# A change to a kernel

A Trainium2 kernel in raw Bass. Each change is traced through the code before it is run; then its result is given, and at the end why.

## The inputs

From the reference program:

~~~python
D_MODEL = 1024
BATCH = 1
SEQ = 512
DEPTH = 1
DEC_BATCH = 8
DEC_SEQ = 4
PAST_LEN = 4096
PAGE_SIZE = 128
MIX_WIDTH = D_MODEL
GROUP_W = MIX_WIDTH // 4
D_FF = 2816
NORM_EPS = 1e-6
A_CONV = 3
A_COLS = 3 * GROUP_W
B_CONV = 31
B_LN_EPS = 1e-5
B_COLS = 2 * GROUP_W
C_HEAD = 64
C_HEADS = GROUP_W // C_HEAD
C_DECAY_LORA = 32
C_A_LORA = 32
C_V_LORA = 16
C_G_LORA = 64
C_GN_EPS = 64e-5
C_COLS = 3 * GROUP_W + C_DECAY_LORA + C_A_LORA + C_G_LORA
POOL_WINDOWS = (2, 4, 8, 16)
POOL_GROUPS = len(POOL_WINDOWS)
POOL_GW = GROUP_W // POOL_GROUPS
POOL_BUF = max(POOL_WINDOWS) - 1
D_COLS = GROUP_W
IN_COLS = A_COLS + B_COLS + C_COLS + D_COLS
kernel_name = 'hymba_style_conv_rwkv7_pool_macaron_decoder_step'
~~~

The reference program's inputs, by name, type and shape:

~~~text
x_prompt: float32 [1, 512, 1024]
x_sample: float32 [8, 4, 1024]
state_conv_a: float32 [1, 8, 2, 256]
state_conv_b: float32 [1, 8, 30, 256]
state_shift_c: float32 [1, 8, 896]
state_wkv_c: float32 [1, 8, 4, 64, 64]
state_pool_d: float32 [1, 8, 15, 256]
ffn1_pre_g: float32 [1, 1024]
ffn1_post_g: float32 [1, 1024]
ffn1_w_gate: float32 [1, 1024, 2816]
ffn1_w_up: float32 [1, 1024, 2816]
ffn1_w_down: float32 [1, 2816, 1024]
mix_pre_g: float32 [1, 1024]
mix_post_g: float32 [1, 1024]
w_in: float32 [1, 1024, 2432]
w_out: float32 [1, 1024, 1024]
a_conv_w: float32 [1, 3, 256]
b_conv_w: float32 [1, 31, 256]
b_conv_b: float32 [1, 256]
b_ln_g: float32 [1, 256]
b_ln_b: float32 [1, 256]
c_mu: float32 [1, 896]
c_w0: float32 [1, 256]
c_w2: float32 [1, 32, 256]
c_a0: float32 [1, 256]
c_a2: float32 [1, 32, 256]
c_g2: float32 [1, 64, 256]
c_v0: float32 [0, 256]
c_v1: float32 [0, 256, 16]
c_v2: float32 [0, 16, 256]
c_k_k: float32 [1, 256]
c_k_a: float32 [1, 256]
c_r_k: float32 [1, 4, 64]
c_ln_g: float32 [1, 256]
c_ln_b: float32 [1, 256]
d_w: float32 [1, 4, 64, 64]
d_scale: float32 [1, 256]
ffn2_pre_g: float32 [1, 1024]
ffn2_post_g: float32 [1, 1024]
ffn2_w_gate: float32 [1, 1024, 2816]
ffn2_w_up: float32 [1, 1024, 2816]
ffn2_w_down: float32 [1, 2816, 1024]
~~~

## The kernel

This version passes the check below. Parts that the changes do not touch are left out, as marked.

~~~python
import numpy as np
from contextlib import ExitStack
import concourse.bass as bass
from concourse import mybir
F32 = mybir.dt.float32
F32R = mybir.dt.float32r
ALU = mybir.AluOpType
ACT = mybir.ActivationFunctionType
MUL, ADD, SUB = ALU.mult, ALU.add, ALU.subtract
P = 128
D = 1024
KD = D // P
NP_, NB, NT = 512, 8, 4
# ... lines 14 to 81 left out
def program(nc, a, o):
    with ExitStack() as ctx:
        sems = {}
        def S(name):
            if name not in sems:
                sems[name] = ctx.enter_context(nc.semaphore(name))
            return sems[name]
# ... lines 89 to 173 left out
        s0t = at("wkv", "s0t", [2, NB, C])
# ... lines 175 to 191 left out
        ps = ctx.enter_context(nc.psum_tensor("ps", [P, 8, 512], F32))
# ... lines 193 to 208 left out
        def load(sp, u0, i, s, src, k):
            sp.wait_ge(S("w_lo"), i * 4 + (u0 + s + 1))
            sp.dma_start(raw[:, s % RAW, 0:k, :].rearrange("p k n -> p (k n)"), src).then_inc(S(f"w_full{s % RAW}"), 16)
        def split_hi(act, u0, i, s, k, skip=0):
            loads = (u0 + s) // RAW + 1 - (SKIP % RAW == s % RAW and u0 + s > SKIP)
            act.wait_ge(S(f"w_full{s % RAW}"), i * 32 + 16 * loads)
            act.wait_ge(S("unit_done"), i * 4 + (u0 + s + 1))
            act.activation(wh[:, s % 4, 0:k, :], raw[:, s % RAW, 0:k, :], ACT.Copy
                           ).then_inc(S("w_hi"), 1 + skip)
        def split_lo(dve, u0, i, s, k, skip=0):
            dve.wait_ge(S("w_hi"), i * 4 + (u0 + s + 1))
            dve.tensor_tensor(wl[:, s % 4, 0:k, :], raw[:, s % RAW, 0:k, :], wh[:, s % 4, 0:k, :].bitcast(F32), SUB
                              ).then_inc(S("w_lo"), 1 + skip)
        def split_ready(pe, u0, i, s):
            pe.wait_ge(S("w_lo"), i * 4 + (u0 + s + 1 + RAW))
        def unit_done(eng, u0, i, s):
            eng.wait_ge(S("unit_done"), i * 4 + (u0 + s + 1 + SPL))
        def product(pe, out, s, order, right_h, right_l, before=None, opens=True, closes=True, parts=(0, 1)):
# ... lines 227 to 419 left out
        def last_units_pe(pe, n, u0, first, order, right_h, right_l, free):
            for d in range(4, KD):
                split_ready(pe, u0, 0, first + d)
# ... lines 423 to 581 left out
        def ffn_sp(sp, q, u0, begun=0):
            u = u0
# ... lines 584 to 592 left out
        def ffn_pe(pe, q, u0, n):
            u, dn = u0, 0
# ... lines 595 to 678 left out
        def ffn_act(act, q, u0, n):
            u = u0
# ... lines 681 to 716 left out
        def ffn_dve(dve, q, u0, n):
            u = u0
# ... lines 719 to 729 left out
                if q and g == 0:
                    split_lo(dve, u + 4, 0, 0, KD)
                    hidden_dve(dve, q, u, 0, f0, 0)
                    for s in range(1, 2 * nf - 4):
                        split_lo(dve, u + 4, s // 4, s % 4, KD)
                        if s % 2:
                            hidden_dve(dve, q, u, s // 4, f0, 1 + s % 4 // 2)
                else:
                    hidden_dve(dve, q, u, 0, f0, 0)
                    with dve.Fori(0, nf // 2 - 1) as i:
                        for s in range(4):
                            split_lo(dve, u + 4, i, s, KD)
                            if s % 2:
                                hidden_dve(dve, q, u, i, f0, 1 + s // 2)
                u += 2 * nf
                for s in range(KD):
                    split_lo(dve, u, 0, s, nf)
                    if s == 1:
                        hidden_dve(dve, q, u - 2 * nf, 0, f0, nf - 1)
                    if s >= 2 and (g < 2 or s < 5):
                        down_dve(dve, q, u, g, s - 2, n)
                    if g == 2 and s == 6:
                        down_dve(dve, q, u, g, 3, n)
                u += KD
            squares_dve(dve, n, 3)
            def leave_half(h, d):
                if h:
                    unit_done(dve, u - KD, 0, d)
                else:
                    dve.wait_ge(S("half_done"), 4 * (n // 2) + d - 3)
                dve.wait_ge(S(f"d_out{q}"), 4 + KD + d + 1)
                c = part_of(h)
                dve.tensor_tensor(f[:, d, c], ps[:, 2 * (d - 4) + h, 0:H], f[:, d, c], ADD).then_inc(S("f_half"), 1)
            if n == 5:
                final_dve(dve, leave_half)
            else:
                hand_over_dve(dve, n, u, leave_half)
        def in_pair(m):
            return m if m < 4 else m % 2
        OUT_D, OUT_A = 5, 4
        OUT0 = NIN + 1
        def in_out(eng, m):
            eng.wait_ge(S("in_dve"), m + 1)
        def steps(t, at_, pad):
            return t[..., at_:at_ + NB * (pad + NT)].rearrange("p (b c) -> p b c", c=pad + NT)[:, :, pad:]
        def comp(t):
            return t.rearrange("p (b c) -> p b c", c=NT)
        def pieces(dst, m, at_, pad):
            src = pair(in_pair(m))
            return ((dst[:, pad:pad + H], src[:, 0], rb[:, 0:H]), (dst[:, pad + H:pad + NP_], src[:, 1, 0:HP], rb[:, H:NP_]),
                    (steps(dst, at_, pad), comp(src[:, 1, HP:H]), comp(rb[:, NP_:N])))
        class Chain:
            def __init__(self, eng, name):
                self.eng, self.name, self.n = eng, name, 0
            def __call__(self, ins):
                self.n += 1
                ins.then_inc(S(self.name), 1)
                self.eng.wait_ge(S(self.name), self.n)
        def mixer_sp(sp):
            for m in range(NIN):
                load(sp, MIX0, 0, m, a["w_in"][m], KD)
# ... lines 791 to 796 stand in the diff
                    in_out(sp, DD1)
                    ds_ = db[:, :, 527:].rearrange("p i (b c) -> p i b c", c=19)
                    for i in range(2):
                        sp.dma_start(o["o_d"][:, i, 0:15], db[:, i, 512:527]).then_inc(S("out_d"), 16)
                        sp.dma_start(o["o_d"][:, i, 15:].rearrange("p (b c) -> p b c", c=15), ds_[:, i, :, 4:]).then_inc(S("out_d"), 16)
            for m in range(4):
                load(sp, MIX0, 0, OUT0 + m, a["w_out"][m], KD)
            sp.wait_ge(S("au"), 2)
            us = ub[:, :, 514:].rearrange("p i (b c) -> p i b c", c=6)
# ... lines 806 to 812 stand in the diff
                sp.dma_start(o["o_b"][:, i, 0:30], zb[:, i, 512:542]).then_inc(S("out"), 16)
                sp.dma_start(o["o_b"][:, i, 30:].rearrange("p (b c) -> p b c", c=30), zs[:, i, :, 4:]).then_inc(S("out"), 16)
            for m in range(4, KD):
                load(sp, MIX0, 0, OUT0 + m, a["w_out"][m], KD)
            sp.wait_ge(S("c_s"), NC_)
            sp.dma_start(o["o_sp"], sfin[:]).then_inc(S("out"), 16)
            sp.wait_ge(S("q10"), 2)
            sp.dma_start(o["o_ss"], s0t[:]).then_inc(S("out"), 16)
        def tap(eng, k, p):
            w = par[:, PCOL["bw"] + 2 * k + p:PCOL["bw"] + 2 * k + p + 1]
            z1 = zb[:, p, k:k + NP_]
            y1 = yb[:, p, 0:NP_]
            if k == 0:
                return eng.tensor_scalar(y1, z1, w, par_("bb", p), MUL, ADD)
            return eng.scalar_tensor_tensor(y1, z1, w, y1, MUL, ADD)
        wide = tmp2[:, 1, 0:NB // 2 * NT * CONVB].rearrange("p (b t k) -> p b t k", b=NB // 2, k=CONVB)
        def windows(eng, n):
            if n >= 8:
                return eng.tensor_scalar(yb[:, n - 8, DT], yb[:, n - 8, DT], par_("bb", n - 8), None, ADD)
            n, what = divmod(n, 2)
            p, h = divmod(n, 2)
            if what == 0:
                z = zb[:, p, 542:].rearrange("p (b c) -> p b c", c=34)[:, 4 * h:4 * h + 4, 0:NT]
                over = bass.AP(z.tensor, z.offset, [list(d) for d in z.ap] + [[1, CONVB]])
                w = par[:, PCOL["bw"] + p:PCOL["bw"] + 2 * CONVB:2].unsqueeze(1).unsqueeze(1)
                return eng.tensor_tensor(wide, over, w.to_broadcast([P, NB // 2, NT, CONVB]), MUL)
            return eng.tensor_reduce(comp(yb[:, p, DT])[:, 4 * h:4 * h + 4], wide, mybir.AxisListType.X, ADD)
        def mixer_pool(pool):
            pool.wait_ge(S("in_sta"), 16)
            pool.wait_ge(S("n_rb"), 5)
            pool.wait_ge(S("h_x_new"), 2 * KD)
            z = lambda name, k, c: stap[:, SCOL[name]:SCOL[name] + 2 * NB * c].rearrange("p (i b c) -> p i b c", i=2, c=c)[:, k]
            pool.memset(pc[:, :, 0:1], 0.0)
            pool.tensor_copy(pc[:, :, 513:].rearrange("p i (b c) -> p i b c", c=5)[:, :, :, 0],
                             stap[:, 0:7 * NB].rearrange("p (i b) -> p i b", b=NB)).then_inc(S("pads"), 1)
            pool.memset(ub[:, :, 0:2], 0.0)
            pool.memset(zb[:, :, 0:30], 0.0)
            for i in range(2):
                pool.tensor_copy(ub[:, i, 514:].rearrange("p (b c) -> p b c", c=6)[:, :, 0:2], z("u", i, 2))
                last = pool.tensor_copy(zb[:, i, 542:].rearrange("p (b c) -> p b c", c=34)[:, :, 0:30], z("z", i, 30))
            last.then_inc(S("pads"), 1)
            in_out(pool, V1)
            s3 = so[:, 0:7 * (1 + NB)].rearrange("p (i c) -> p i c", i=7)
            pool.tensor_copy(s3[:, :, 0:1], pc[:, :, 512:513])
            pool.tensor_copy(s3[:, :, 1:], pc[:, :, 513:].rearrange("p i (b c) -> p i b c", c=5)[:, :, :, 4]).then_inc(S("so"), 1)
            pool.wait_ge(S("xm"), 7)
            pool.wait_ge(S("so"), 1)
            pool.memset(db[:, :, 0:15], 0.0)
            for i in range(2):
                last = pool.tensor_copy(db[:, i, 527:].rearrange("p (b c) -> p b c", c=19)[:, :, 0:15], z("d", i, 15))
            last.then_inc(S("pads"), 1)
            in_out(pool, DD1)
            pool.wait_ge(S("lora"), 6)
            pool.wait_ge(S("pads"), 3)
            pool.tensor_tensor(d1[:, :, 1:], db[:, :, 1:], db[:, :, :-1], ADD).then_inc(S("pool_d"), 1)
            pool.wait_ge(S("pool_d"), 1)
            pool.tensor_tensor(d2[:, :, 3:], d1[:, :, 3:], d1[:, :, 1:-2], ADD).then_inc(S("pool_d"), 1)
            pool.wait_ge(S("pool_d"), 2)
            pool.tensor_tensor(d1[:, 1, 7:], d2[:, 1, 7:], d2[:, 1, 3:-4], ADD).then_inc(S("pool_d"), 1)
            pool.wait_ge(S("pool_d"), 3)
            pool.tensor_tensor(d2[64:P, 1, 15:], d1[64:P, 1, 15:], d1[64:P, 1, 7:-8], ADD).then_inc(S("pool_d"), 1)
            do = Chain(pool, "pool_steps")
            pool.wait_ge(S("pool_d"), 4)
            pool.wait_ge(S("fac"), 2)
            pool.wait_ge(S("out_d"), OUT_D * 16)
            pool.wait_ge(S("out_a"), OUT_A * 16)
            in_out(pool, NIN - 1)
            do(pool.memset(sst[:], 0.0))
            for t in range(4):
                wkv_pool(pool, t, do)
        NSTAGE = 13
# ... lines 884 to 890 stand in the diff
                STAGES.append((t, s))
                if t < 3 and s in (8, 9):
# ... lines 893 to 899 stand in the diff
            step = BESIDE.get((t, s), "none")
            if step[0] in "qx":
                TURNS[0].append((step[0], int(step[1:])))
            if step in ("b_mean", "b_var"):
                TURNS[0].append(("b", 0 if step == "b_mean" else 1))
        TURNS[0].append(("b", 2))
        def side(name):
            return 1 if name in TURNS[1] else 0
        def bank(name, p):
            return ps[:, 2 * (1 - side(name)) + p]
        def left(pe, name, p):
            if name[0] == "r":
                pe.wait_ge(S(f"r{name[2]}"), 2 * name[1] + p + 1)
            elif name[0] == "q":
                pe.wait_ge(S(f"q{name[1]}"), p + 1)
            elif name[0] == "x":
                pe.wait_ge(S("q10"), name[1] + 1)
            else:
                pe.wait_ge(S(("b_cen", "b_dev", "b_norm")[name[1]]), (2, 1, 2)[name[1]])
        def freed(pe, name, p):
            turns = TURNS[side(name)]
            n = turns.index(name) - 1
            while n >= 0 and turns[n][0] == "x" and turns[n][1] != p:
                n -= 1
            if n >= 0:
                left(pe, turns[n], p)
        def freed_all(pe, k):
            for name in TURNS[1 - k][-2:]:
                for p in range(2):
                    left(pe, name, p)
        def wait_job(eng, t, s, p):
            eng.wait_ge(S("job"), 2 * STAGES.index((t, s)) + p + 1)
        hp = [slice(0, 64), slice(64, P)]
        HC = "p (h c) -> p h c"
        def span(t, c):
            return slice(P * t + C * c, P * t + C * c + C)
        def keys(of, rows, p, t, c):
            return of[p][rows, 2 * P * t + P * c:2 * P * t + P * c + P]
        def rows(c):
            return hp[1 - c]
        def cols(c):
            return slice(C * (1 - c), C * (1 - c) + C)
        def wkv_pe(pe, t, s):
            tok_ = slice(P * t, P * t + P)
            def job(p):
                freed(pe, ("r", t, s), p)
                return bank(("r", t, s), p)
            for p in range(2):
                if s == 0:
                    b = job(p)
                    for c in range(2):
                        pe.transpose(b[:, P * c:P * c + P], keys(hk, slice(0, P), p, t, c), ident)
                    last = pe.transpose(b[:, 2 * P:3 * P], v[:, p, tok_], ident)
                elif s == 1:
                    continue
                elif s == 2:
                    b = job(p)
                    pe.wait_ge(S("tt1"), t + 1)
                    for h in range(2):
                        for c in range(2):
                            last = pe.matmul(b[hp[c], C * h:C * h + C], tt_[hp[c], t % 2, p, 1, h], ident[hp[c], C * c:C * c + C],
                                             start=True, stop=True)
# ... lines 962 to 985 left out
                                             ar[hp[h], p, :, span(t, c)], start=True, stop=True)
                last.then_inc(S("job"), 2)
            if (t, s) == (0, 1):
                in_out(pe, NIN - 1)
                pe.wait_ge(S("d_out_y"), 2)
            if s == 4:
                if t >= 2:
                    pe.wait_ge(S("c_u"), 2 * (t - 2) + 2)
                for p in range(2):
                    pe.wait_ge(S("ak"), 2 * t + 2)
                    pe.wait_ge(S("r0"), 2 * t + p + 1)
                    for h in range(2):
                        k = P * p + C * h
                        for c in range(2):
                            last = pe.matmul(ps[rows(c), 4 + t % 2, k:k + C], akb[hp[c], p, h], bv[hp[c], t % 2, p, 2, C * h:C * h + C],
                                             start=k == 0, stop=t == 0, skip_group_check=True)
                if t == 0:
                    last.then_inc(S("c_injob"), 1)
        def chain_pe(pe, t, hop):
            if hop == "none":
                return
            k = t % 2
            if hop in ("in0", "in1"):
                c = int(hop[2])
                ch = 2 * t + c
                if ch:
                    pe.wait_ge(S("c_s"), ch)
                    for p in range(2):
                        last = pe.matmul(ps[rows(c), 4 + k, P * p:P * p + P], ar[:, p, 0, span(t, c)], sst[:, (ch - 1) % 2, p],
                                         start=False, stop=True, skip_group_check=True)
                    last.then_inc(S("c_injob"), 1)
                    pe.wait_ge(S("dg"), 2 * t + c)
                    for p in range(2):
                        pe.matmul(ps[:, 6, P * p:P * p + P], dg[:, p, c], sst[:, (ch - 1) % 2, p], start=p == 0, stop=False,
                                  skip_group_check=True)
                if c == 1:
                    out_pe(pe, t, 0)
            elif hop in ("u0", "u1"):
                c = int(hop[1])
                pe.wait_ge(S("c_in"), 2 * t + c + 1)
                for p in range(2):
                    pe.wait_ge(S("r12"), 2 * t + p + 1)
                    for h in range(2):
                        q = P * p + C * h
                        last = pe.matmul(ps[rows(c), 4 + k, 256 + q:256 + q + C], tf[rows(c), p, h],
                                         rhs[rows(c), p, C * h:C * h + C], start=True, stop=True)
                last.then_inc(S("c_ujob"), 1)
            elif hop in ("s0", "s1"):
                c = int(hop[1])
                ch = 2 * t + c
                pe.wait_ge(S("uv"), t + 1)
                pe.wait_ge(S("c_u"), ch + 1)
                for p in range(2):
                    last = pe.matmul(ps[:, 6, P * p:P * p + P], bv[:, k, p, c], uv[:, k, p, c], start=ch == 0 and p == 0, stop=True,
                                     skip_group_check=True)
                last.then_inc(S("c_sjob"), 1)
            else:
                out_pe(pe, t, 1)
        def out_pe(pe, t, c):
            ch, k = 2 * t + c, t % 2
            if c == 0 and t:
# ... lines 1047 to 1052 stand in the diff
                    pe.matmul(ps[:, 7, own], sst[:, (ch - 1) % 2, p], ar[:, p, 1, span(t, c)], start=p + c == 0, stop=False,
                              skip_group_check=True)
                for h in range(2):
                    last = pe.matmul(ps[hp[h], 7, own], uv[:, k, p, c, C * h:C * h + C], rbk[:, k, p, h, cols(c)],
                                     start=ch == 0 and p == 0, stop=True, skip_group_check=True)
            if c == 1:
                last.then_inc(S("c_yjob"), 1)
        def wkv_act(act, t, s):
            def done(p):
                wait_job(act, t, s, p)
                return bank(("r", t, s), p)
            for p in range(2):
                if s == 0:
                    act.activation(bv[:, t % 2, p].rearrange("p a b -> p (a b)"), done(p)[:, 0:3 * P], ACT.Copy).then_inc(S("r0"), 1)
                if s == 2:
                    act.activation(tt_[:, t % 2, p, 0], done(p)[:, 0:P].rearrange(HC, h=2), ACT.Copy).then_inc(S("r2"), 1)
                if s in (4, 6, 8, 10):
                    act.activation(tt_[:, t % 2, p].rearrange("p k h c -> p (k h c)"), done(p)[:, 0:2 * P], ACT.Copy).then_inc(S(f"r{s}"), 1)
                if s == 12:
                    act.activation(tf[:, p], done(p)[:, P:2 * P].rearrange(HC, h=2), ACT.Copy).then_inc(S("r12"), 1)
        yc = ar[:, :, 0, :]
        def chain_act(act, t, hop):
            k = t % 2
            two = "p (a b) -> p a b"
            if hop in ("in0", "in1"):
                c = int(hop[2])
                act.wait_ge(S("c_injob"), 2 * t + c + 1)
                act.activation(rhs[rows(c)], ps[rows(c), 4 + k, 0:256].rearrange(two, a=2), ACT.Copy).then_inc(S("c_in"), 1)
# ... lines 1081 to 1086 stand in the diff
                act.wait_ge(S("c_sjob"), ch + 1)
                act.wait_ge(S("pool_steps"), 1)
                for h in range(2):
                    dst = sst[hp[h], ch % 2, :, C * h:C * h + C] if ch < NC_ - 1 else sfin[hp[h]]
                    last = act.activation(dst, ps[hp[h], 6, 0:256].rearrange(two, a=2)[:, :, C * h:C * h + C], ACT.Copy)
                last.then_inc(S("c_s"), 1)
            if hop == "y":
                act.wait_ge(S("c_yjob"), t + 1)
                act.activation(yc[:, :, P * t:P * t + P], ps[:, 7, 0:256].rearrange(two, a=2), ACT.Copy).then_inc(S("y_out"), 1)
        def wkv_pool(pool, t, do):
            for s in range(NSTAGE):
                if s == 0:
                    pool.wait_ge(S("r0"), 2 * t + 2)
                    do(pool.tensor_copy(uv[0:64, t % 2, :, 0], bv[0:64, t % 2, :, 2]))
                    do(pool.tensor_copy(uv[64:P, t % 2, :, 1], bv[64:P, t % 2, :, 2]))
                    pool.sem_inc(S("uv"), 1)
                q_pool(pool, BESIDE.get((t, s), "none"), do)
            for c in range(2):
                if t or c:
                    if t:
                        pool.wait_ge(S("c_s"), 2 * t)
                    for p in range(2):
                        do(pool.tensor_scalar(dg[:, p, c], ident, pend[:, p, 2 * t + c:2 * t + c + 1], None, MUL))
                    pool.sem_inc(S("dg"), 1)
        def wkv_dve(dve, t, s, fill):
            def done(p):
                wait_job(dve, t, s, p)
                return bank(("r", t, s), p)
            def scores(u):
                return ps[:, 2:4].rearrange("p h (i c w k) -> p h i c w k", i=2, c=2, w=2)
            def own(u, c, kind):
                return scores(u)[hp[c if kind == "b" else 1 - c], :, :, c, 0]
            hik = "p i h k -> p h i k"
            strict = C_("mask", C).unsqueeze(1).unsqueeze(1)
            if s == 1:
                wait_job(dve, t, s, 1)
                for c in range(2):
                    dve.tensor_tensor(nib[hp[c], t % 2].rearrange(hik), own(t, c, "b"), strict[hp[c]].to_broadcast([64, 2, 2, C]), MUL
                                      ).then_inc(S("near"), 1)
                four = nib[:, t % 2].rearrange("p i h k -> p (i h) k")
                dve.wait_ge(S("near"), 3 * t + 2)
                dve.tensor_tensor(four, four, C_("idc", C).unsqueeze(1).to_broadcast([P, 4, C]), ADD).then_inc(S("near"), 1)
                dve.wait_ge(S("near"), 3 * t + 3)
                dve.tensor_tensor(tt_[:, t % 2, :, 1], nib[:, t % 2], C_("lev", C).unsqueeze(1).unsqueeze(1).to_broadcast([P, 2, 2, C]), MUL
                                  ).then_inc(S("tt1"), 1)
            elif s % 2:
                l = s // 2
                for p in range(2):
                    dve.tensor_tensor(xx[:, p], done(p)[:, 0:P].rearrange(HC, h=2),
                                      C_("lev", C, l * C).unsqueeze(1).to_broadcast([P, 2, C]), MUL).then_inc(S(f"r{s}"), 1)
            if (t, s) == (0, 1) or s == 11 and t < 3:
                u = t if s == 1 else t + 1
                for c in range(2):
                    r = hp[1 - c]
                    dve.tensor_tensor(akb[r].rearrange(hik), own(u, c, "k"), strict[r].to_broadcast([64, 2, 2, C]), MUL).then_inc(S("ak"), 1)
                upto = C_("mask", P, C).rearrange(HC, h=2).unsqueeze(1).to_broadcast([P, 2, 2, C])
                for h in range(2):
                    dve.tensor_tensor(rbk[:, u % 2, :, h].rearrange("p i (c k) -> p i c k", c=2), scores(u)[:, h, :, :, 1], upto, MUL
                                      ).then_inc(S("r1"), 1)
            if s % 2 and (s > 1 or t == 0):
                fill(FILL[(t, s)])
        DT = slice(NP_, N)
# ... lines 1149 to 1153 left out
        def q_pe(pe, step):
# ... lines 1155 to 1158 left out
            for p in range(2):
# ... lines 1160 to 1173 left out
                if step == "q3":
                    b = job(3, p)
                    pe.wait_ge(S("in_s0"), 16)
                    for h in range(2):
                        for n in range(NB):
                            own = slice(NP_ + NT * n, NP_ + NT * n + NT)
                            last = pe.matmul(b[hp[h], 0:2 * NS].rearrange("p (k t) -> p k t", k=2)[:, :, NT * n:NT * n + NT],
                                             s0t[hp[h], p, n], ar[hp[h], p, :, own], start=True, stop=True)
# ... lines 1182 to 1234 left out
            if step == "b_mean":
# ... lines 1236 to 1244 left out
                last.then_inc(S("b_mean"), 1)
            if step == "b_var":
# ... lines 1247 to 1253 left out
            if step == "b_root":
# ... lines 1255 to 1261 left out
        def q_act(act, step):
# ... lines 1263 to 1266 left out
            if step == "y0":
# ... lines 1268 to 1270 left out
            if step in ("y0", "y1", "y2", "y3"):
# ... lines 1272 to 1274 left out
            for p in range(2):
# ... lines 1276 to 1291 left out
                if step == "b_mean":
                    act.wait_ge(S("b_cen"), p + 1)
                    act.activation(tmp2[:, p], yb[:, p], ACT.Square).then_inc(S("b_sq"), 1)
            if step == "b_var":
# ... lines 1296 to 1312 left out
        def q_dve(dve, step):
            if step in ("y0", "y1", "y2", "y3"):
# ... lines 1315 to 1317 left out
            for p in range(2):
# ... lines 1319 to 1346 left out
                if step == ("x0", "x1")[p]:
                    wait_q(dve, 10, p)
                    for n in range(NB):
                        last = dve.scalar_tensor_tensor(s0t[:, p, n], s0t[:, p, n], pend[:, p, NC_ + n:NC_ + n + 1],
                                                        bank(("x", p), p)[:, C * n:C * n + C], MUL, ADD)
                    last.then_inc(S("q10"), 1)
            if step == "b_root":
# ... lines 1354 to 1358 left out
            if step == "b_mean":
                dve.wait_ge(S("b_mean"), 1)
                for p in range(2):
                    dve.scalar_tensor_tensor(halves(yb[:, p]), pair(1 - side(("b", 0))), -1.0 / G, halves(yb[:, p]), MUL, ADD).then_inc(S("b_cen"), 1)
            if step == "b_var":
# ... lines 1364 to 1371 left out
            k = Y_ORDER[n]
            dve.tensor_tensor(xl[:, k], y32[k], xh[:, k].bitcast(F32), SUB).then_inc(S("y_lo"), 1)
        def mixer_pe(pe):
            A, B = pair(2), pair(3)
            ramp_pe(pe, 1, MIX0)
            for m in range(4, NIN):
                split_ready(pe, MIX0, 0, m)
                in_out(pe, {4: 0, 5: 1}.get(m, m - 2))
                product(pe, pair(in_pair(m)), m % 4, range(KD), xh, xl).then_inc(S("unit_done"), 2 if m == NIN - 1 else 1)
                if m in (4, 5, 6):
                    rows = (slice(0, 32), slice(32, 64), slice(64, P))[m - 4]
                    in_out(pe, 3)
                    for p in range(2):
                        pe.wait_ge(S("lo2"), 1)
                        if m > 4:
                            pe.wait_ge(S("lora_out"), 2 * (m - 4) - 1 + p)
                        for n in range(2):
                            last = pe.matmul((A, B)[p][:, n], lora_w[rows, P * p:P * p + P],
                                             (lo if m == 5 else lo2)[rows, n * H:n * H + H], start=True, stop=True)
                        last.then_inc(S("lora"), 1)
                if m == 7:
                    pe.wait_ge(S("lora_out"), 5)
                    pe.wait_ge(S("kk_sq"), 2)
                    for p in range(2):
                        for t in range(5):
                            c = (p * 5 + t) * 2
                            last = pe.matmul(ps[:, 4, c:c + 2], kt[:, p, tok(t)], hsel, start=True, stop=True)
                    last.then_inc(S("kk_sum"), 1)
                if m == 8:
                    pe.wait_ge(S("kk_rec"), 1)
                    pe.wait_ge(S("lora_out"), 6)
                    for p in range(2):
                        spread_pe(pe, 4 + 2 * p, 5 + 2 * p, p).then_inc(S("kk_spread"), 1)
                if m == 10:
                    for p in range(2):
                        pe.wait_ge(S("kk"), p + 1)
                        pe.wait_ge(S("rk"), p + 1)
                        for n in range(2):
                            last = pe.matmul((A, B)[p][:, n], hb, bo[:, p, n * H:n * H + H], start=True, stop=True)
                        last.then_inc(S("bo_sum"), 1)
                if m == 17:
                    pe.wait_ge(S("bonus"), 2)
                    for p in range(2):
                        pe.wait_ge(S("diff"), p + 1)
                        for n in range(2):
                            last = pe.matmul((A, B)[p][:, n], dwbd[:, p], yd[:, p, n * H:n * H + H], start=True, stop=True)
                        last.then_inc(S("d_map"), 1)
            in_out(pe, NIN - 2)
            pe.wait_ge(S("fac"), 2)
            for t, s in STAGES:
                wkv_pe(pe, t, s)
                if t:
                    chain_pe(pe, t - 1, HOPS.get(s, "none"))
                q_pe(pe, BESIDE.get((t, s), "none"))
            ad, b_, late = Y_ORDER[:4], Y_ORDER[4:6], Y_ORDER[6:]
            def y_ready(j):
                pe.wait_ge(S("y_lo"), Y_ORDER.index(j) + 1)
            def part(m, order):
                product(pe, pair(m), (OUT0 + m) % 4, order, xh, xl, y_ready, opens=order[0] == Y_ORDER[0], closes=False)
            chain_pe(pe, 3, "in0")
            freed_all(pe, 0)
# ... lines 1433 to 1447 stand in the diff
            pe.wait_ge(S("y_out"), 4)
            pe.wait_ge(S("q9"), 2)
            for p in range(2):
                for n in range(2):
                    last = pe.matmul(pair(2 + p)[:, n], hb, yc[:, p, n * H:n * H + H], start=True, stop=True)
                last.then_inc(S("c_mean"), 1)
            part(1, ad[1:4])
            pe.wait_ge(S("c_sq"), 2)
            for p in range(2):
                for t in range(5):
                    c = (p * 5 + t) * 2
                    last = pe.matmul(ps[:, 4, c:c + 2], kt[:, p, tok(t)], hsel, start=True, stop=True)
            last.then_inc(S("c_sum"), 1)
            part(0, b_[0:1])
            pe.wait_ge(S("c_rec"), 1)
            for p in range(2):
                spread_pe(pe, 4 + 2 * p, 5 + 2 * p, p).then_inc(S("c_spread"), 1)
            part(0, b_[1:2])
            part(1, b_)
            for m in range(2):
                product(pe, pair(m), (OUT0 + m) % 4, late, xh, xl, y_ready, opens=False).then_inc(S("unit_done"), 1)
            for m in range(2, 4):
                split_ready(pe, MIX0, 0, OUT0 + m)
                product(pe, pair(m), (OUT0 + m) % 4, Y_ORDER, xh, xl).then_inc(S("unit_done"), 1)
            def out_free(m):
                pe.wait_ge(S("o_out"), m - 3)
            last_units_pe(pe, 3, MIX0, OUT0, Y_ORDER, xh, xl, out_free)
        def spread_pe(pe, big, small, p):
            for t in range(5):
                out, right = (ps[:, big, tok(t)], ident) if t < 4 else (ps[:, small, 0:NS], ident[:, P - NS:P])
                for h in range(2):
                    c = (p * 5 + t) * 2 + h
                    last = pe.matmul(out[C * h:C * h + C], st[:, 2, c:c + 1].to_broadcast([P, C]), right, start=True, stop=True)
            return last
        def mixer_act(act):
            for m in range(3, NIN + 2):
                if m == 3:
                    split_hi(act, MIX0, 0, 4, KD)
                    split_hi(act, MIX0, 0, 5, KD)
                if m >= 6:
                    split_hi(act, MIX0, 0, m if m < NIN else m + 1, KD, skip=m == NIN - 1)
                if m - 2 in (BG0, BG1):
                    in_out(act, m - 2)
                    act.activation(yb[:, m - 2 - BG0], yb[:, m - 2 - BG0], ACT.Sigmoid).then_inc(S("b_gate"), 1)
                if m == 19:
                    for p in range(2):
                        act.wait_ge(S("d_map"), p + 1)
                        act.activation(halves(yd[:, p]), pair(2 + p), ACT.Copy, scale=par_("ds", p)).then_inc(S("d_out_y"), 1)
                if m == 3:
                    act.wait_ge(S("xm"), 1)
                    act.activation(lo2[0:32], lo[0:32], ACT.Tanh)
                    act.activation(lo2[64:P], lo[64:P], ACT.Sigmoid).then_inc(S("lo2"), 1)
                if m == 5:
                    for p in range(2):
                        act.wait_ge(S("lora"), p + 1)
                        act.activation(halves(bt[:, p]), pair(2 + p), ACT.Sigmoid, bias=par_("w0", p)).then_inc(S("lora_out"), 1)
                if m == 6:
                    for p in range(2):
                        act.wait_ge(S("lora"), 2 + p + 1)
                        act.activation(halves(bh[:, p]), pair(2 + p), ACT.Sigmoid, bias=par_("a0", p)).then_inc(S("lora_out"), 1)
                if m == 7:
                    for p in range(2):
                        act.wait_ge(S("lora"), 4 + p + 1)
                        act.activation(halves(gg[:, p]), pair(2 + p), ACT.Copy).then_inc(S("lora_out"), 1)
                    for p in range(2):
                        act.wait_ge(S("kkraw"), p + 1)
                        act.activation(kt[:, p], ar[:, p, 0], ACT.Square).then_inc(S("kk_sq"), 1)
                if m == 8:
                    act.wait_ge(S("kk_max"), 1)
                    act.activation(st[:, 1, 0:20], st[:, 0, 0:20], ACT.Sqrt).then_inc(S("kk_root"), 1)
                if m in (9, 10):
                    p = m - 9
                    act.wait_ge(S("dsum"), p + 1)
                    act.activation(pend[:, p, 0:NC_], ll[:, p, 0:NP_].rearrange("p (k c) -> p k c", c=C)[:, :, C - 1], ACT.Exp, scale=-CD)
                    act.activation(pend[:, p, NC_:], comp(ll[:, p, DT])[:, :, NT - 1], ACT.Exp, scale=-CD)
                    act.activation(kt[:, p], ll[:, p], ACT.Exp, scale=CD)
                    act.activation(bt[:, p], bt[:, p], ACT.Exp, scale=-CD)
                    act.activation(kh[:, p], kh[:, p], ACT.Exp, scale=-CD).then_inc(S("exps"), 1)
                    act.wait_ge(S("exps"), 2 * p + 1)
                    act.activation(ll[:, p], ll[:, p], ACT.Exp, scale=-CD).then_inc(S("exps"), 1)
            act.wait_ge(S("out_d"), OUT_D * 16)
            act.wait_ge(S("diff"), 2)
            for t, s in STAGES:
                wkv_act(act, t, s)
# ... lines 1532 to 1538 stand in the diff
                act.wait_ge(S("c_cen"), p + 1)
                act.activation(kt[:, p], yc[:, p], ACT.Square).then_inc(S("c_sq"), 1)
            act.wait_ge(S("c_sum"), 1)
            act.activation(st[:, 1, 0:20], ps[:, 4, 0:20], ACT.Sqrt, scale=1.0 / C, bias=C_("eps", 1, 2)).then_inc(S("c_root"), 1)
            for n in (4, 5):
                act.wait_ge(S("b_y"), n - 3)
                split_y_hi(act, n)
            for p in range(2):
                act.wait_ge(S("c_y"), p + 1)
                split_y_hi(act, 6 + p)
            for m in range(4):
                if m == 2:
                    split_hi(act, MIX0, 0, OUT0 + 4 + m, KD)
                act.wait_ge(S("o_out"), m + 1)
                squares_act(act, 3, m, f[:, m], par_("g3", m))
                if m != 2:
                    split_hi(act, MIX0, 0, OUT0 + 4 + m, KD)
        def mixer_dve(dve):
            do = Chain(dve, "dve_steps")
            do(dve.tensor_scalar(onemka[:], par[:, PCOL["ka"]:PCOL["ka"] + 2], -1.0, 1.0, MUL, ADD))
            taps = 0
            TAPS = [(k, p) for k in range(CONVB) for p in range(2)]
            for n in range(10):
                TAPS.insert(2 * CONVB - 9 + 2 * n, (n, None))
            def fill(count):
                nonlocal taps
                for _ in range(count):
                    if taps < len(TAPS):
                        k, p = TAPS[taps]
                        if p is None:
                            if k:
                                dve.wait_ge(S("wide"), k)
                            windows(dve, k).then_inc(S("wide"), 1)
                            taps += 1
                            continue
                        if k == 0:
                            dve.wait_ge(S("glu"), p + 1)
                        else:
                            dve.wait_ge(S(f"taps{p}"), k)
                        tap(dve, k, p).then_inc(S(f"taps{p}"), 1)
                        taps += 1
            def shifted(n):
                j, w = C_TILE[n], n % 2
                dst = {LORA: lo, K0: kp[:, 0], K1: kp[:, 1], R0: ar[:, 0, 1], R1: ar[:, 1, 1], V0: v[:, 0], V1: v[:, 1]}[n]
                row, t_ = pc[:, j], tmp2[:, w]
                four = row[:, 513:].rearrange("p (b c) -> p b c", c=5)
                in_out(dve, n)
                dve.wait_ge(S("pads"), 1)
                if n >= 2:
                    dve.wait_ge(S("xm"), n - 1)
                dve.tensor_tensor(t_[:, 0:NP_], row[:, 0:NP_], row[:, 1:513], SUB)
                do(dve.tensor_tensor(comp(t_[:, DT]), four[:, :, 0:4], four[:, :, 1:5], SUB))
                mu = par_("mu", j)
                dve.scalar_tensor_tensor(dst[:, 0:NP_], t_[:, 0:NP_], mu, row[:, 1:513], MUL, ADD)
                dve.scalar_tensor_tensor(comp(dst[:, DT]), comp(t_[:, DT]), mu, four[:, :, 1:5], MUL, ADD).then_inc(S("xm"), 1)
            def pool_means():
                dve.wait_ge(S("pool_d"), 4)
                for g in range(4):
                    i, rows = g // 2, slice(64 * (g % 2), 64 * (g % 2) + 64)
                    s_ = (d1, d2)[g % 2][rows, i]
                    z, w = db[rows, i], con[rows, CCOL["wcol"] + i:CCOL["wcol"] + i + 1]
# ... lines 1600 to 1636 left out
            for m in range(2, NIN + 2):
# ... lines 1638 to 1660 left out
                if n in (AH0, AH1):
# ... lines 1662 to 1664 left out
                    u1, u2 = ub[:, i, 0:514], ub[:, i, 514:].rearrange("p (b c) -> p b c", c=6)
                    for k in range(3):
                        w = par[:, PCOL["aw"] + 2 * k + i:PCOL["aw"] + 2 * k + i + 1]
                        y1, y2 = ya[:, i, 0:NP_], comp(ya[:, i, DT])
                        if k == 0:
                            dve.tensor_scalar(y1, u1[:, k:k + NP_], w, None, MUL)
                            do(dve.tensor_scalar(y2, u2[:, :, k:k + NT], w, None, MUL))
                        else:
                            dve.scalar_tensor_tensor(y1, u1[:, k:k + NP_], w, y1, MUL, ADD)
                            do(dve.scalar_tensor_tensor(y2, u2[:, :, k:k + NT], w, y2, MUL, ADD))
# ... lines 1675 to 1736 left out
            q_dve(dve, "b_root")
# ... lines 1738 to 1847 left out
def pack(inp):
# ... lines 1849 to 1879 left out
    out["s0"] = np.ascontiguousarray(w.transpose(2, 4, 1, 0, 3).reshape(P, 2, NB, C))
# ... lines 1881 to 1891 left out
    sp = r["o_sp"].reshape(2, C, 2, C).transpose(2, 0, 3, 1).reshape(1, 1, 4, C, C)
# ... lines 1893 to 1906 left out
~~~

## The check

Each version is built for the chip and then run in the instruction-level simulator with its race detector on. The run must end, and the outputs must be finite and agree with the reference within bounds. A version can fail by a data race, a semaphore race, a deadlock, NaN or inf, wrong values, a read of memory that it has not written, or a refusal by the build. The simulator fills memory that was never written with NaN and refuses most reads of bytes that still belong to an earlier tile.

## Change 1, to the kernel above

~~~diff
--- before.py
+++ after.py
@@ -791,6 +791,8 @@
                 if m == 3:
                     sp.wait_ge(S("n_sum"), 5)
                     sp.dma_start(stap[:], a["sta"]).then_inc(S("in_sta"), 16)
+                if m == 11:
+                    sp.dma_start(s0t[:], a["s0"]).then_inc(S("in_s0"), 16)
                 if m == DD1 + 4:
                     sp.wait_ge(S("so"), 1)
                     sp.dma_start(o["o_shift"], so[:, 0:7 * (1 + NB)].rearrange("p (i c) -> p i c", i=7)).then_inc(S("out_d"), 16)
@@ -806,7 +808,6 @@
             for i in range(2):
                 sp.dma_start(o["o_a"][:, i, 0:2], ub[:, i, 512:514]).then_inc(S("out_a"), 16)
                 sp.dma_start(o["o_a"][:, i, 2:].rearrange("p (b c) -> p b c", c=2), us[:, i, :, 4:]).then_inc(S("out_a"), 16)
-            sp.dma_start(s0t[:], a["s0"]).then_inc(S("in_s0"), 16)
             sp.wait_ge(S("glu"), 2)
             zs = zb[:, :, 542:].rearrange("p i (b c) -> p i b c", c=34)
             for i in range(2):
@@ -884,7 +885,7 @@
         HOPS = {2: "in0", 3: "u0", 4: "s0", 5: "in1", 6: "u1", 7: "s1", 8: "y"}
         BESIDE = {(0, 2): "q0", (0, 3): "q1", (0, 4): "q2", (0, 5): "q3", (0, 6): "q4", (0, 7): "q5", (0, 12): "q6",
                   (1, 2): "q7", (1, 4): "q8", (1, 6): "q9", (1, 7): "w2", (2, 2): "w3", (2, 3): "x0", (2, 5): "x1",
-                  (2, 4): "y0", (2, 6): "y1", (3, 3): "y2", (3, 5): "y3", (3, 11): "b_mean", (3, 12): "b_var"}
+                  (2, 4): "y0", (2, 6): "y1", (3, 3): "y2", (3, 5): "y3", (3, 9): "b_mean", (3, 11): "b_var"}
         STAGES = [(0, 0), (0, 1)]
         for t in range(4):
             for s in range(2, NSTAGE):
@@ -893,7 +894,7 @@
                     STAGES.append((t + 1, s - 8))
         FILL = {(0, 1): 4}
         for t in range(4):
-            FILL.update({(t, s): n for s, n in zip((3, 5, 7, 9, 11), (3, 3, 3, 2, 3) if t < 3 else (4, 3, 3, 3, 0))})
+            FILL.update({(t, s): n for s, n in zip((3, 5, 7, 9, 11), ((3, 3, 3, 2, 3), (4, 4, 3, 2, 3), (4, 4, 3, 2, 3), (3, 3, 3, 0, 0))[t])})
         TURNS = [[], []]
         for t, s in STAGES:
             TURNS[s >= 2].append(("r", t, s))
@@ -1047,6 +1048,8 @@
                 pe.wait_ge(S("y_out"), t)
             if c == 0:
                 pe.wait_ge(S("r1"), 2 * t + 2)
+            else:
+                pe.wait_ge(S("c_u"), ch + 1)
             for p in range(2):
                 own = slice(P * p + C * c, P * p + C * c + C)
                 if ch:
@@ -1081,6 +1084,8 @@
             if hop in ("u0", "u1"):
                 c = int(hop[1])
                 act.wait_ge(S("c_ujob"), 2 * t + c + 1)
+                if t + c == 0:
+                    act.wait_ge(S("out_a"), OUT_A * 16)
                 act.activation(uv[rows(c), k, :, c], ps[rows(c), 4 + k, 256:512].rearrange(two, a=2), ACT.Copy).then_inc(S("c_u"), 1)
             if hop in ("s0", "s1"):
                 ch = 2 * t + int(hop[1])
@@ -1433,15 +1438,15 @@
             split_ready(pe, MIX0, 0, OUT0)
             part(0, ad[0:1])
             chain_pe(pe, 3, "u0")
+            q_pe(pe, "b_root")
             part(0, ad[1:2])
             chain_pe(pe, 3, "s0")
             part(0, ad[2:3])
             chain_pe(pe, 3, "in1")
             part(0, ad[3:4])
             chain_pe(pe, 3, "u1")
-            q_pe(pe, "b_root")
+            chain_pe(pe, 3, "y")
             chain_pe(pe, 3, "s1")
-            chain_pe(pe, 3, "y")
             freed_all(pe, 1)
             split_ready(pe, MIX0, 0, OUT0 + 1)
             part(1, ad[0:1])
@@ -1532,7 +1537,7 @@
                 if t:
                     chain_act(act, t - 1, HOPS.get(s, "none"))
                 q_act(act, BESIDE.get((t, s), "none"))
-            for hop in ("in0", "u0", "s0", "in1", "u1", "s1", "y"):
+            for hop in ("in0", "u0", "s0", "in1", "u1", "y", "s1"):
                 chain_act(act, 3, hop)
             q_act(act, "b_silu")
             for p in range(2):
~~~

### Trace

1. Hunks in order.
 - `mixer_sp`: the DMA into `s0t` (sem `in_s0`) moves from after the `o_a` stores to after the load of unit 11.
 - `BESIDE`: `b_mean` moves (3,11)→(3,9), `b_var` (3,12)→(3,11); both use the side-0 banks.
 - `FILL`: tap counts per (t, s), touching `yb`, `zb` and `wide` in `tmp2`.
 - `out_pe`: with c==1, a new PE wait on `c_u`.
 - `chain_act`: before the first `uv` write, a new wait on `out_a`.
 - `mixer_pe` tail: `b_root` moves up after `u0`; `y` (bank 7) now precedes `s1` (bank 6).
 - `mixer_act` tail: `"y"` now precedes `"s1"`.

2. `s0t` load. Does the first reader still wait? `q3` has `pe.wait_ge(S("in_s0"), 16)` and one DMA gives 16. The name and bytes are unchanged. The DMA follows `load(... 11 ...)`, which waits for `w_lo >= MIX0 + 12`. Whether the "wkv" region shares bytes with something live at that time depends on the layout in left-out lines; the printed lines show no conflicting access. Left open.

3. New Act wait on `out_a`. SP issues two DMAs for each of i = 0, 1, so the total is 64 = `OUT_A * 16`. Can it close a cycle? Pool already waits for this value before `do(pool.memset(sst[:], 0.0))`, and Act's `s0` hop waits for `pool_steps` 1. The new wait comes one chunk step earlier, at hop `u0` of t=0. SP needs `au` 2 and four loads, which do not depend on that hop in the printed code. No cycle appears. The wait replaces an ordering formerly obtained through the DMA that was moved.

4. `FILL` totals. Old: 4 + 3·14 + 13 = 59. New: 4 + 14 + 16 + 16 + 9 = 59. `TAPS` has 62 + 10 = 72 entries, so 13 are done before the stages in both versions. Old work ends at (3,9); new work ends at (3,7), and `b_mean` is at (3,9), after it. The first window is index 53, the 41st fill here: old cumulative 41 is reached at (2,7); new 38 at (2,3) and 42 at (2,5). Thus `wide` is written from (2,5). Any other `tmp2` user at that time is in left-out lines; Act's `Square` into `tmp2[:, p]` waits for `b_cen`, after the windows. The tuple index `[t]` is valid for 0..3.

5. `b_mean` at (3,9): are banks 2, 3 free? In `TURNS[0]` the name before ("b", 0) is ("r", 3, 1); `left` waits for `r1 >= 7` and `8`. DVE gives those at (2,11) with u=3, the last reads of `scores(3)`; the `near` and `ak` reads precede them in the FIFO DVE queue. ("b", 1) waits for `b_cen` 2, ("b", 2) for `b_dev` 1. Cross-engine order: PE (3,9), `b_mean`, (3,10), (3,11), `b_var`; DVE and Act follow the same `STAGES` list, so each printed wait looks backward. This closes.

6. `b_root` earlier on PE. It uses side 0 (banks 2, 3), while `part(0, …)` uses pair 0, banks 0 and 1. DVE's `b_root` comes after its stages, and the printed PE and Act chain hops do not depend on it. `freed_all(pe, 1)` still follows and waits for `b_dev` 1 and `b_norm` 2 before `part(1, …)`. Its inner lines are left out.

7. `out_pe` wait: for t=3, ch=7, so `c_u >= 8`. Act gives the eighth increment at hop `u1`, before its `y`. For t<3, hop `y` (s=8) follows `s1` (s=7), whose wait on `c_u` has the same value. The lower part of `uv` comes from Act; the upper from Pool, covered by `uv >= 4` at `s0`. `sst[:, 0]` is covered by `c_s` 7 at `in1`. The read of `uv` is ordered.

8. Swap of `y` and `s1`, engine side. PE: `u1`, `y` (`c_yjob` 4), `s1` (`c_sjob` 8). Act: `u1`, `y` (waits `c_yjob` 4, reads bank 7, `y_out` 4), then `s1` (waits `c_sjob` 8, reads bank 6 into `sfin`, `c_s` 8). Both orders agree, so no deadlock. Act's `yc` write overwrites `ar[:, :, 0]` for t=3, which PE read at `in1`, before `c_yjob`. The bank 6 sum still gets the `dg` product first and then `s1`.

9. Who relied on `y_out` 4 coming after `s1`? After the chain PE does `pe.wait_ge(S("y_out"), 4)`, `pe.wait_ge(S("q9"), 2)`, then `pe.matmul(pair(2 + p)[:, n], hb, yc…)` for p, n in 0..1. By the usage `ps[:, 2:4]` / `pair(1)`, pair m is banks 2m, 2m+1: pair 2 is banks 4, 5 and pair 3 is banks 6, 7. So p=1, n=0 writes bank 6. Act's last reads of bank 6 are the two activations from `ps[hp[h], 6, 0:256]` in `s1`.
 In the old order Act did `s1` and then `y`; ScalarE is strict FIFO, so `y_out` 4 covered the bank 6 read. In the new order `y_out` 4 is raised before that read.

10. Does another wait cover it? `c_s` 8 is awaited in the printed code only by SP. `freed_all(pe, 1)` waits for `b_dev` and `b_norm`; the printed sequence puts DVE `b_root` outside Act's chain, and Act's `b_silu` comes after it. If left-out lines raised `b_norm` from `b_silu`, the order would close, but the early move of `b_root` and its DVE step suggest a DVE increment. `split_ready` of OUT0+1 and `y_ready` of the first Y entry concern work from before the chain. `q9` is from (1,6). `c_u` 8 precedes the read. No printed line orders Act's `s1` read before the matmul.

11. What the pair is: TensorE writing and ScalarE reading bank 6 over the same quadrants and columns. The Trainium skill's PSUM page states that such an overlap is a collision error, and that the guard must be by bank and quadrant. `part(1, ad[0:1])` lies between in time, but is no synchronization with Act.

12. Weighing: the load's region and the hidden b steps remain possible faults, while the bank 6 pair follows from printed lines whatever the timing. The forecast is a data race on PSUM bank 6 between Act's final state copy and the `c_mean` matmul.

Verdict before the run: it fails with a data race (chance of passing: 12 in 100).

### Result

The version failed with a data race.

~~~text
PsumBankConflict: PSUM bank conflict (core 0): Activation READ(ps) and the earlier PE WRITE(ps) both use PSUM bank 6, partitions 0-31, and nothing orders them: the earlier instruction is PE instruction #4996 and engine Activation is only synchronized with PE instructions through #4987.
Prior Instruction I-4782 :  PE Matmult out=[dt.float32@ps_set+3072:[[4096, 128], [1, 272]]] in=[dt.float32@ar_58_set+1088:[[2176, 128], [1, 272]], dt.float32@con_set+256:[[1741, 128], [1, 128]]] start_tensor_calc=True stop_tensor_calc=True tile_size=(128, 128) tile_position=(0, 0) 
Current Instruction I-7843 : ACT Activation wait:S[pool_steps]>=1 out=[dt.float32@sfin_84_set:[[128, 64], [1, 128]]] in=[dt.float32@ps_set+3072:[[4096, 64], [128, 2], [1, 64]], 0, 1, 0] func=ActivationFunctionType.Copy 
~~~

## Trying a fix

Step 9 found it: PE I-4782 is the `c_mean` matmul into bank 6, and Activation I-7843, filling `sfin`, is synchronized with PE only through #4987, before #4996. PE needs `c_s` at `NC_` before p=1; p=0 uses banks 4 and 5, so it can stay early.

~~~diff
--- before.py
+++ after.py
@@ -1454,4 +1454,6 @@
             pe.wait_ge(S("q9"), 2)
             for p in range(2):
+                if p:
+                    pe.wait_ge(S("c_s"), NC_)
                 for n in range(2):
                     last = pe.matmul(pair(2 + p)[:, n], hb, yc[:, p, n * H:n * H + H], start=True, stop=True)
~~~

`c_s` is raised once per chunk by the last state copy, so `NC_` covers both bank 6 reads. That copy waits for `c_sjob` 8, which PE raises earlier in its queue, so no cycle forms. Bank 7 is covered by `y_out` 4, and bank 5 by the copy at `u1` before it. The moved `b_root` and the layout of `s0t` rest on left-out lines and remain the risk. Chance of passing: 88 in 100.

The patched version passed the check.

The run confirms that PE's wait for `c_s` at `NC_` orders the bank 6 pair, and that the simulator finds no second fault in the moved load, the tap counts or the early `b_root`; the patched version was not run on a chip. The patch cures the fault and keeps `y` before `s1`. It gives up the overlap of Act's last state copy with the p=1 matmuls and with what PE has queued after them. The guard adds no wait before the p=0 matmuls.

## Why change 1 failed

The deciding rule is from the Trainium skill's PSUM page: TensorE and ScalarE may not touch one bank and quadrant at once. It reports an error and mostly wrong data for colliding readers, so the results on a chip can be wrong; this was not run on one. In the passing kernel `s1` precedes `y` on Act, whose queue that page calls strict FIFO, so `y_out` 4 there follows the bank 6 read.

The trace in hindsight. The forecast of a data race was right. Step 9 decided it, and step 10 rightly found no other printed wait that covers the pair. Step 3's "replaces an ordering formerly obtained through the DMA that was moved" rests partly on left-out lines: the printed code shows that `q3` waited for a load issued after the `o_a` stores, and that this wait precedes `c_ujob` 1 on PE, but not that `uv` shares bytes with what those stores read. Step 4's 13 taps done beforehand is inferred from 72 − 59, and step 2 left the region of `s0t` open. Step 10 guessed who raises `b_norm`; the message settles that nothing orders the pair. The patched version keeps every hunk of the change, the swap of `y` and `s1` included, and passes, so the simulator found no fault in the moved load, the tap counts and the early `b_root`; for a chip that is not shown.

To carry over. When two hops are swapped on an engine, list every wait on the semaphore of the hop that moves earlier, and check whether its waiter also relied on the displaced hop's reads and writes being finished, in PSUM or elsewhere, and whether another wait orders them.
